# A change to a kernel

A Trainium2 kernel in Tile. Each change is traced through the code before it is run; then its result is given, and at the end why.

## The inputs

From the reference program:

~~~python
D_MODEL = 1024
BATCH = 1
SEQ = 1024
DEPTH = 1
CTX_LEN = 256
GRID_W = 64
W_LRU = 1024
LRU_HEADS = 16
LRU_HEAD_DIM = W_LRU // LRU_HEADS
CONV_W = 4
LRU_C = 8.0
W_FFT = 512
FFT_GROUPS = 4
FFT_GROUP_DIM = W_FFT // FFT_GROUPS
W_POOL = 512
POOL_WINDOWS = (2, 4, 8, 16)
POOL_GROUPS = len(POOL_WINDOWS)
POOL_GROUP_DIM = W_POOL // POOL_GROUPS
N_BRANCH = 3
IN_COLS = 2 * W_LRU + 2 * W_FFT + 2 * W_POOL + N_BRANCH * D_MODEL
SPLIT_POINTS = tuple(int(v) for v in np.cumsum([W_LRU, W_LRU, W_FFT, W_FFT, W_POOL, W_POOL]))
RMS_EPS = 1e-6
POS_BASE = 10000.0
kernel_name = "hybrid_rglru_fourier_pool_dit"
_first_inputs = setup_inputs
_narrow_inputs = setup_inputs
~~~

The reference program's inputs, by name, type and shape:

~~~text
x: float32 [1, 1024, 1024]
c: float32 [1, 1024]
ctx: float32 [1, 256, 1024]
c_ctx: float32 [1024]
norm_g: float32 [1, 1024]
ada_w: float32 [1, 1024, 3072]
ada_b: float32 [1, 3072]
w_in: float32 [1, 1024, 7168]
conv_w: float32 [1, 4, 1024]
conv_b: float32 [1, 1024]
lru_wa: float32 [1, 2, 16, 64, 64]
lru_ba: float32 [1, 2, 1024]
lru_wx: float32 [1, 2, 16, 64, 64]
lru_bx: float32 [1, 2, 1024]
lru_lam: float32 [1, 2, 1024]
fft_w: float32 [1, 4, 128, 128]
pool_w: float32 [1, 4, 128, 128]
pool_scale: float32 [1, 512]
proj_a: float32 [1, 1024, 1024]
proj_b: float32 [1, 512, 1024]
proj_c: float32 [1, 512, 1024]
w_out: float32 [1, 1024, 1024]
final_g: float32 [1024]
~~~

## The kernel

This version passes the check below. Parts that the changes do not touch are left out, as marked.

~~~python
from contextlib import ExitStack
import concourse.bass as bass
import concourse.tile as tile
from concourse import mybir
from concourse._compat import with_exitstack
F32 = mybir.dt.float32
F32R = mybir.dt.float32r
AF = mybir.ActivationFunctionType
ALU = mybir.AluOpType
D = 1024
T = 1024
TC = 256
NK = 8
HALF = 512
EPS = 1e-6
WINS = (2, 4, 8, 16)
O_NG, O_AB, O_CW, O_CB, O_BA, O_BX, O_LAM, O_PS = 0, 8, 32, 64, 72, 88, 104, 120
N_SMALL = 124
B_ULRU, B_ZLRU, B_UF, B_ZF, B_UP, B_ZP, B_G = 0, 8, 16, 20, 24, 28, 32
@with_exitstack
def tile_hybrid_mixer(
# ... lines 22 to 41 left out
    k_row: bass.AP,
    k_col: bass.AP,
    out: bass.AP,
    dbg=None,
):
# ... lines 47 to 69 stand in the diff
        return pacc.tile([128, 1024], F32, tag="acc", name=name)
# ... lines 71 to 79 stand in the diff
    def f(t):
        return t.bitcast(F32)
    def act(o, i, func=AF.Identity, **kw):
        S.activation(out=o, in_=i, func=func, **kw)
    def tt(o, a, b, op):
        V.tensor_tensor(o, a, b, op=op)
    def stt(o, a, s, b, op0, op1, **kw):
        V.scalar_tensor_tensor(o, a, s, b, op0=op0, op1=op1, **kw)
    def dump(name, ap):
        if dbg is not None and name in dbg:
            SP.dma_start(out=dbg[name], in_=ap)
    def split(hi, lo, src, eng="act", low="dve"):
        if eng == "act":
            S.copy(hi, src)
        elif eng == "pool":
            G.tensor_scalar(hi, src, 1.0, 0.0, op0=ALU.mult, op1=ALU.add)
        else:
            V.tensor_copy(hi, src)
        (G if low == "pool" else V).tensor_tensor(lo, src, f(hi), op=ALU.subtract)
    class Weight:
# ... lines 100 to 107 left out
        def low(self, eng):
            eng.tensor_tensor(self.lo, self.raw, f(self.hi), op=ALU.subtract)
            self.raw = None
        def ready(self, eng="act", low="dve"):
            if self.raw is not None:
                self.mk()
                split(self.hi, self.lo, self.raw, eng, low)
                self.raw = None
            return self
    class Queue:
# ... lines 118 to 120 left out
        def load(self, n):
            while len(self.made) < min(n, len(self.items)):
                key, src, shape, two = self.items[len(self.made)]
                self.made.append((key, Weight(key, src, shape, two)))
        def start(self):
            self.load(self.AHEAD)
        def get(self, key):
            for k, w in self.made:
                if k == key:
                    return w
            raise KeyError(key)
        def take(self, key, eng="act", ahead=1, low="dve"):
            assert self.items[self.pos][0] == key, (key, self.items[self.pos][0])
            self.load(self.pos + 1 + max(self.AHEAD, ahead))
            w = self.made[self.pos][1].ready(eng, low)
            for n in range(ahead):
                if self.pos + 1 + n < len(self.made):
                    self.made[self.pos + 1 + n][1].ready(eng, low)
            self.made[self.pos] = (key, None)
            self.pos += 1
            return w
    def mm3(o, pairs, first=True, last=True):
        n = len(pairs)
        for i, (wh, wl, xh, xl) in enumerate(pairs):
            PE.matmul(out=o, lhsT=wl, rhs=xh, start=first and i == 0, stop=False)
            PE.matmul(out=o, lhsT=wh, rhs=xl, start=False, stop=False)
            PE.matmul(out=o, lhsT=wh, rhs=xh, start=False, stop=last and i == n - 1)
    sml = const.tile([128, N_SMALL], F32, name="sml")
# ... lines 149 to 157 left out
    c8 = sc[:, 48:64]
    c4 = sc[:, 64:80]
    tmp = [sc[:, 80 + 16 * i:96 + 16 * i] for i in range(4)]
    rss = sc[:, 144:160]
    ht = {}
    ch = [None] * 2
    cl = [None] * 2
    def hs(k, h):
        return ht[k, h][:, 0:HALF], ht[k, h][:, HALF:T]
    def proj_half(o, w, h, ks=range(NK), **kw):
        mm3(o[:, h * HALF:(h + 1) * HALF],
            [(w.hi[:, k, :], w.lo[:, k, :]) + hs(k, h) for k in ks], **kw)
# ... lines 170 to 172 left out
    def item(key):
# ... lines 174 to 177 left out
        n = int(key[-1])
        if key[:-1] == "bd":
            return key, bdw[n], (128, 4, 128), True
        if key[:-1] == "pa":
            return key, pa[n], KK, False
# ... lines 183 to 190 stand in the diff
    with tc.manual_schedule():
        later = []
        def flush():
            todo = later[:]
            later.clear()
            for t in todo:
                t()
# ... lines 198 to 201 left out
        act(rss[:, 0:1], eps, AF.Exp)
        SP.dma_start(out=sml, in_=small)
        SP.dma_start(out=edge, in_=k_edge)
        SP.dma_start(out=pos, in_=k_pos)
        xt = [f4(f"x{k}") for k in range(NK)]
# ... lines 207 to 215 stand in the diff
        SP.dma_start(out=sb[0], in_=cc[0:1, :].to_broadcast([128, 1024]))
        load_ada(0)
        wt["u0"] = Weight("wu0", in_block(B_ULRU))
        load_ada(1)
        wt["z0"] = Weight("wz0", in_block(B_ZLRU))
        load_ada(2)
# ... lines 222 to 228 stand in the diff
            v = xt[k][:, h0 * HALF:h1 * HALF].rearrange("p (r c) -> p r c", c=64)
            m = (h1 - h0) * n
            if k < 4:
                e = pos[:, k * 16 + h0 * n:k * 16 + h1 * n].unsqueeze(2).to_broadcast([128, m, 64])
# ... lines 233 to 241 stand in the diff
        def warm_up(n):
            for _ in range(n):
                PE.matmul(out=pre_ps[:, 0:512], lhsT=warm[:, 0:128], rhs=warm, start=True, stop=True)
        def rstd_part(vs, pss):
            for v, ps in zip(vs, pss):
                act(v, ps, AF.Ln, scale=1.0 / D, bias=eps)
            for v in vs:
                act(v, v, AF.Exp, scale=-0.5)
        def dot_v(t, v, dst):
# ... lines 251 to 264 left out
        def xr(k, sl, eng):
            eng.tensor_tensor(xt[k][:, sl], xt[k][:, sl], rstd[:, sl], op=ALU.mult)
        def h_hi(k):
            sc_, sh_ = gsc[0][:, k:k + 1], shc[0][:, k:k + 1]
            for h in range(2):
                act(hs(k, h)[0], xt[k][:, H[h]], bias=sh_, scale=sc_)
            for h in range(2):
                act(xt[k][:, H[h]], xt[k][:, H[h]], bias=sh_, scale=sc_)
        def h_lo(k, eng):
# ... lines 274 to 286 stand in the diff
        def ctx_dot(m, eng):
            k, is_sh = m // 2, m % 2
            eng(ada_t.pop(k if is_sh else 8 + k), 1, (shc if is_sh else gsc)[1][:, k:k + 1])
        lam = sml[:, O_LAM:O_LAM + 16]
        t0, t1, t2, t3 = tmp
# ... lines 292 to 310 left out
        ps = [sm("ss0"), sm("ss1")]
# ... lines 312 to 333 left out
        V.tensor_copy(wt["u0"].mk(), wt["u0"].raw)
# ... lines 335 to 344 left out
        fix(1, 0)
        xr(1, FULL, V)
        xr(2, FULL, G)
        wt["z1"].ready("pool", "pool")
# ... lines 349 to 355 stand in the diff
        mod(2)
        h_lo(1, V)
        wave(1, ("u0", "z0"))
# ... lines 359 to 370 stand in the diff
            new_h(k)
            h_hi(k)
            if k < NK - 1:
                mod(k + 1)
# ... lines 375 to 394 left out
        psc = sm("ssc")
        rc = rstd[:, 0:TC]
        sq = junkg[0]
        def ctx_square():
            for i in range(2):
                act(junkg[i], cx[i].rearrange("p k t -> p (k t)"), AF.Square)
            G.tensor_tensor(sq, sq, junkg[1], op=ALU.add)
            for n in (2 * TC, TC):
                G.tensor_tensor(sq[:, 0:n], sq[:, 0:n], sq[:, n:2 * n], op=ALU.add)
        def ctx_sum():
            PE.matmul(out=psc[:, 0:TC], lhsT=ones, rhs=sq[:, 0:TC], start=True, stop=True)
        def ctx_scale(k):
            fix(k, 1)
            v = cx[k // 4][:, k % 4, :]
            stt(v, v, gsc[1][:, k:k + 1], rc, ALU.mult, ALU.mult)
            act(ch[k // 4][:, k % 4, :], v, bias=shc[1][:, k:k + 1])
        def ctx_low(k):
            v = cx[k // 4][:, k % 4, :]
            stt(cl[k // 4][:, k % 4, :], v, shc[1][:, k:k + 1], f(ch[k // 4])[:, k % 4, :], ALU.add, ALU.subtract)
        A = {}
        def preload(func):
            act(rss[:, 0:1], eps, func)
        def U(j, eng="pool", low="dve"):
            w = wt[f"u{j}"] = queue.take(f"u{j}", eng, 2, low)
            pacc_t[f"u{j}"] = acc(f"u{j}")
            for h in range(2):
                proj_half(pacc_t[f"u{j}"], w, h)
        def C(j):
            w = wt.pop(f"u{j}")
            o = pacc_t[f"c{j}"] = sm(f"c{j}")
            mm3(o[:, 0:TC], [(w.hi[:, k, :], w.lo[:, k, :], ch[k // 4][:, k % 4, :], cl[k // 4][:, k % 4, :])
                             for k in range(NK)])
        def Z(j, eng="pool"):
            w = queue.take(f"z{j}", eng)
            pacc_t[f"z{j}"] = acc(f"z{j}")
# ... lines 430 to 566 stand in the diff
            stt(t, t, 1.0, sbg, ALU.mult, ALU.mult, accum_out=gtc[:, d:d + 1])
            tt(gtc[:, d:d + 1], gtc[:, d:d + 1], sml[:, O_AB + 16 + d:O_AB + 17 + d], ALU.add)
        ops = {}
# ... lines 570 to 581 stand in the diff
            tt(a, c, a, ALU.subtract)
            tt(c, c, b, ALU.subtract)
            tt(d, d, c, ALU.subtract)
        def op_split(kk, eng="dve", low="pool"):
            for nm, src in zip(("T3", "T1", "T2", "T4"), quarters.pop(kk)):
# ... lines 587 to 622 stand in the diff
            def prep(self, i):
                x11, x12 = (self.raw[0][:, sl] for sl in H)
                x21, x22 = (self.raw[1][:, sl] for sl in H)
                if i == 0:
# ... lines 627 to 635 left out
                elif i == 4:
                    src = x12
                    G.tensor_tensor(src, src, self.s, op=ALU.subtract)
                elif i == 5:
                    src = x21
# ... lines 641 to 650 stand in the diff
                     for kk in range(4)])
            def evac(self, i):
                ps = self.ps.pop(i)[:, 0:HALF]
                if i < 2:
                    t = self.t[i] = f2(f"c{self.n}_{i}")
# ... lines 656 to 703 stand in the diff
                V.tensor_copy(u[:, 512:513], ue[:, 256:257])
                keep(f"UF{g}", u)
            return [sums, differences, cosines, sines]
        def pool(g, u):
            w = WINS[g]
            hw = w // 2
            st = [u]
# ... lines 711 to 719 stand in the diff
                return go
            def tail():
                cur = st[-1]
                sf = p1.tile([128, 16], F32, tag="t1", name=f"sf{g}")
# ... lines 724 to 731 left out
                if hw > 1:
                    ro = 15 + sum(x // 2 - 1 for x in WINS[:g])
                    tt(q[:, T - hw + 1:T], sf[:, 1:hw], edge[:, ro:ro + hw - 1], ALU.mult)
                    tt(q[:, T - hw + 1:T], q[:, T - hw + 1:T], u[:, T - hw + 1:T], ALU.subtract)
# ... lines 736 to 750 stand in the diff
                pairs.append(Pair(len(pairs), *todo[len(pairs)]))
            return pairs[n]
        def prep_to(n):
            nonlocal done
# ... lines 755 to 784 stand in the diff
        def y_split(j):
            yh[j], yl[j] = r4(f"yh{j}"), r4(f"yl{j}")
            split(yh[j], yl[j], yf[j])
# ... lines 788 to 803 stand in the diff
                if i == 0:
                    queue2.start()
                if i == 3:
                    queue2.get("pa0").ready()
                for j in ((0,), (1, 2), (3,), (4,), (5,))[i - 2] if i > 1 else ():
                    y_split(j)
# ... lines 810 to 823 stand in the diff
                    mm3(o[:, H[h]], [(w.hi[:, k, :], w.lo[:, k, :], yh[k][:, H[h]], yl[k][:, H[h]]) for k in ks],
                        first=0 in ks, last=NK - 1 in ks)
            flush()
            tt(g, g, o, ALU.mult)
        tabs = {}
        TW = (774, 1024, 512)
        def load_tabs():
            off = 0
            for n, wd in enumerate(TW):
                lo = f4(f"tf{n}", (128, wd))
                SP.dma_start(out=lo, in_=k_tab[:, off:off + wd])
                tabs[n] = lo
                off += wd
# ... lines 837 to 843 stand in the diff
                n, sl = 0, slice(b * 258, (b + 1) * 258)
            elif cls < 3:
                n, sl = 1, slice((cls - 1) * 512 + b * 256, (cls - 1) * 512 + (b + 1) * 256)
            else:
                n, sl = 2, slice(b * 256, (b + 1) * 256)
# ... lines 849 to 855 left out
        def group_dft():
            cg, fw = pq["cg"], pq["fw"]
            pq["h"], pq["l"] = [], []
            for n in range(2):
                ps = sm(f"pq{n}")
                PE.matmul(out=ps, lhsT=cg[:, n * 128:(n + 1) * 128], rhs=fw, start=True, stop=True)
                hi, lo = r2(f"pqh{n}"), r2(f"pql{n}")
# ... lines 863 to 866 left out
        def load_fold(g):
            w = fetch(f"UF{g}", f4(f"fo{g}"))
            fh, fl = r4(f"fh{g}"), r4(f"fl{g}")
            ex = p1.tile([128, 2, 128], F32R, tag="t1", name=f"ex{g}")
# ... lines 871 to 875 left out
        def S1(g):
            fh, fl, ex = ff.pop(("f", g))
            o, o2 = acc(f"s1_{g}"), sm(f"s1e_{g}")
            for b in range(8):
                n = b // 4
                ph, pl = pq["h"][n][:, g * 128:(g + 1) * 128], pq["l"][n][:, g * 128:(g + 1) * 128]
                sl = slice(b * 128, (b + 1) * 128)
# ... lines 883 to 885 left out
            ah, al = r4(f"ah{g}"), r4(f"al{g}")
            split(ah, al, o)
            xe = p1.tile([128, 2, 128], F32R, tag="t1", name=f"xe{g}")
            split(xe[:, 0, :], xe[:, 1, :], o2[:, 0:128])
# ... lines 890 to 902 stand in the diff
                    prs.append((ah[:, sl], al[:, sl]) + table(cls, b))
                if cls == 0:
# ... lines 905 to 913 stand in the diff
            cv = c[:, 0:512].rearrange("p (k e) -> p k e", e=2)
            tt(cv, cv, sv, ALU.add)
            z = fetch(f"ZF{g}", f4(f"zf{g}"))
            tt(y[:, 0:512], y[:, 0:512], z[:, 0:512], ALU.mult)
# ... lines 918 to 920 left out
        def load_poolw():
            raw = f4("pwf", (128, 512))
# ... lines 923 to 925 left out
        def load_pool(g):
# ... lines 927 to 929 left out
        def MP(g):
            ph, pl = ff.pop(("p", g))
            o = acc(f"mp{g}")
            sl = slice(g * 128, (g + 1) * 128)
# ... lines 934 to 944 left out
        group_dft()
        split_tabs()
        load_poolw()
        load_fold(0)
        def run(keys):
# ... lines 950 to 956 stand in the diff
                sl = slice(h * HALF, (h + 1) * HALF)
                mm3(o[:, sl], [(w.hi[:, g0 + g, :], w.lo[:, g0 + g, :], ys[g][0][:, sl],
                                ys[g][1][:, sl]) for g in range(4)])
        gtb = f4("gtb")
# ... lines 961 to 964 left out
        def gate_row(h):
            ps = sm(f"gt{h}")
            PE.matmul(out=ps, lhsT=ones, rhs=diag[h].rearrange("p d c -> p (d c)"), start=True, stop=True)
            S.copy(gtb[:, H[h]], ps)
        ident = p1.tile([128, 128], F32, tag="t1", name="ident")
        SP.dma_start(out=ident, in_=k_mat[:, 128:256])
# ... lines 971 to 997 left out
                gate_row(d - 4)
            if d > 4:
                load_wo(d - 5)
        mh, ml = [None] * 8, [None] * 8
# ... lines 1002 to 1008 stand in the diff
            woh[k], wol[k] = r4(f"woh{k}"), r4(f"wol{k}")
            split(woh[k], wol[k], raw, "act", "pool")
        for d in range(8):
            if d < 6:
# ... lines 1013 to 1022 left out
            g2, m = gates.pop((2, d)), macc[d]
            tt(g2, g2, o, ALU.mult)
            tt(m, m, g2, ALU.add)
        msplit(7)
        dump("m2", f(ml[7]))
        fgt = f4("fgt")
        SP.dma_start(out=fgt, in_=fg.to_broadcast([128, 1024]))
        colt = f2("colt")
# ... lines 1031 to 1037 stand in the diff
                SP.dma_start(out=er[r * 64:(r + 1) * 64, :],
                             in_=k_row[2 * i + r:2 * i + r + 1, :].to_broadcast([64, 512]))
            G.tensor_tensor(xp[i][:, 0:512], xp[i][:, 0:512], er, op=ALU.add)
            G.tensor_tensor(xp[i][:, 512:1024], xp[i][:, 512:1024], colt, op=ALU.add)
        for i in range(3):
            load_res(i)
        po = {}
        def WO(i, ks, first, last):
            if first:
                po[i] = acc(f"o{i}")
            for h in range(2):
                sl = slice(h * HALF, (h + 1) * HALF)
                mm3(po[i][:, sl], [(mh[k][:, i * 128:(i + 1) * 128], ml[k][:, i * 128:(i + 1) * 128],
                                    woh[k][:, sl], wol[k][:, sl]) for k in ks], first=first, last=last)
        def finish(i):
# ... lines 1053 to 1056 left out
            for h in range(2):
                sl = slice(h * HALF, (h + 1) * HALF)
# ... lines 1059 to 1064 left out
            for h in range(2):
                sl = slice(h * HALF, (h + 1) * HALF)
# ... lines 1067 to 1122 left out
    th = lambda k: 2 * np.pi * ((t * k[None, :]) % 1024) / 1024
    ke, ko = 2 * np.arange(256), 2 * np.arange(256) + 1
    ke0 = 2 * np.arange(258)
    ce = np.cos(th(ke0))
# ... lines 1127 to 1129 left out
    co, se, so = np.cos(th(ko)), np.sin(th(ke)), np.sin(th(ko))
# ... lines 1131 to 1144 left out
    bd = np.zeros((8, 128, 4, 128), np.float32)
# ... lines 1146 to 1171 left out
def kernel(**inputs):
# ... lines 1173 to 1176 left out
    for name, a in zip(_NAMES, _layout(inputs)):
        arrays[f"in_{name}"] = a
        args.append(nc.dram_tensor(f"in_{name}", a.shape, mybir.dt.from_np(a.dtype), kind="ExternalInput").ap())
    args.append(nc.dram_tensor("out", (T, D), F32, kind="ExternalOutput").ap())
# ... lines 1181 to 1184 left out
~~~

## The check

Each version is built for the chip and then run in the instruction-level simulator with its race detector on. The run must end, and the outputs must be finite and agree with the reference within bounds. A version can fail by a data race, a semaphore race, a deadlock, NaN or inf, wrong values, a read of memory that it has not written, or a refusal by the build. The simulator fills memory that was never written with NaN and refuses most reads of bytes that still belong to an earlier tile. Tile gives a tile its slot at its first write; tiles of one tag take their slots in the order in which the code first writes them, while other ready work may be reordered; a deadlock over slots is found when the kernel is built.

## Change 1, to the kernel above

~~~diff
--- before.py
+++ after.py
@@ -47,23 +47,18 @@
     nc = tc.nc
     V, S, G, PE, SP = nc.vector, nc.scalar, nc.gpsimd, nc.tensor, nc.sync
     const = ctx.enter_context(tc.tile_pool(name="const", bufs=1))
-    p4 = ctx.enter_context(tc.tile_pool(name="p4", bufs=37))
-    p5 = ctx.enter_context(tc.tile_pool(name="p5", bufs=9))
-    p2 = ctx.enter_context(tc.tile_pool(name="p2", bufs=4))
+    p4 = ctx.enter_context(tc.tile_pool(name="p4", bufs=46))
+    p2 = ctx.enter_context(tc.tile_pool(name="p2", bufs=8))
     p1 = ctx.enter_context(tc.tile_pool(name="p1", bufs=3))
-    pacc = ctx.enter_context(tc.tile_pool(name="pacc", bufs=3, space=bass.MemoryType.PSUM))
+    pacc = ctx.enter_context(tc.tile_pool(name="pacc", bufs=2, space=bass.MemoryType.PSUM))
     pd = ctx.enter_context(tc.tile_pool(name="pd", bufs=1, space=bass.MemoryType.DRAM))
-    psm = ctx.enter_context(tc.tile_pool(name="psm", bufs=2, space=bass.MemoryType.PSUM))
+    psm = ctx.enter_context(tc.tile_pool(name="psm", bufs=4, space=bass.MemoryType.PSUM))
     def f4(name, shape=(128, 1024)):
         return p4.tile(list(shape), F32, tag="t4", name=name)
-    def f5(name, n=1280):
-        return p5.tile([128, n], F32, tag="t5", name=name)
     def f2(name, shape=(128, 512)):
         return p2.tile(list(shape), F32, tag="t2", name=name)
     def r4(name, shape=(128, 1024)):
         return p4.tile(list(shape), F32R, tag="t4", name=name)
-    def r5(name, n=1280):
-        return p5.tile([128, n], F32R, tag="t5", name=name)
     def r2(name, shape=(128, 512)):
         return p2.tile(list(shape), F32R, tag="t2", name=name)
     def acc(name):
@@ -71,9 +66,10 @@
     def sm(name):
         return psm.tile([128, 512], F32, tag="sm", name=name)
     kept = {}
-    def keep(key, t):
-        d = kept[key] = pd.tile([128, 1024], F32, tag="k_" + key, name="k_" + key)
-        SP.dma_start(out=d, in_=t)
+    def keep(key, t, part=slice(0, 1024)):
+        if key not in kept:
+            kept[key] = pd.tile([128, 1024], F32, tag="k_" + key, name="k_" + key)
+        SP.dma_start(out=kept[key][:, part], in_=t)
     def fetch(key, t):
         SP.dma_start(out=t, in_=kept.pop(key))
         return t
@@ -183,8 +179,7 @@
         if key[:-1] == "pb":
             return key, pb[n], KK, False
         return key, pc[n], KK, False
-    seq = ("u1 z2 z3 bd0 z4 g0 bd1 u2 z5 bd2 u3 z6 bd3 u4 z7 bd4 u5 g1 bd5 u6 g2 bd6 u7 g3 bd7 g4 "
-           "g5").split()
+    seq = "u1 z2 z3 u2 u3 u4 u5 u6 u7".split()
     queue = Queue([item(k) for k in seq])
     seq = ("pa0 pa1 pa2 pa3 pa4 pa5 pa6 pa7 pb0 pb1 pb2 pb3 pc0 pc1 pc2 pc3").split()
     queue2 = Queue([item(k) for k in seq])
@@ -207,9 +202,9 @@
         ada_t = {}
         def load_ada(k):
             for n in (8 + k, k):
-                ada_t[n] = f5(f"ada{n}", 1024) if n in (12, 13, 14, 15) else f4(f"ada{n}")
+                ada_t[n] = f4(f"ada{n}")
                 SP.dma_start(out=ada_t[n], in_=ada[n])
-        sb = [f5("sb0", 1024), f5("sb1", 1024)]
+        sb = [f4("sb0"), f4("sb1")]
         wt = {}
         for k in range(NK):
             SP.dma_start(out=xt[k], in_=xT[k])
@@ -222,7 +217,6 @@
         wt["z1"] = Weight("wz1", in_block(B_ZLRU + 1))
         load_ada(3)
         SP.dma_start(out=sb[1], in_=cc[1:2, :].to_broadcast([128, 1024]))
-        load_ada(4)
         cx = []
         def add_pos(k, h0=0, h1=2):
             n = HALF // 64
@@ -233,9 +227,9 @@
             else:
                 e = pos[:, 64 + (k - 4) * 64:64 + (k - 3) * 64].unsqueeze(1).to_broadcast([128, m, 64])
             V.tensor_tensor(v, v, e, op=ALU.add)
-        rstd = f5("rstd", 1024)
+        rstd = f4("rstd")
         junk = p2.tile([128, 1024], mybir.dt.bfloat16, tag="t2", name="junk")
-        junkg = [f5("junkg0", 1024), f5("junkg1", 1024)]
+        junkg = [f4("junkg0"), f4("junkg1")]
         pre_ps = acc("warm")
         H = [slice(0, HALF), slice(HALF, T)]
         FULL = slice(0, T)
@@ -274,13 +268,16 @@
             for h in range(2):
                 hi, lo = hs(k, h)
                 eng.tensor_tensor(lo, xt[k][:, H[h]], f(hi), op=ALU.subtract)
+            keep(f"x{k}", xt[k])
         def wave(k, names):
             for n in range(3):
                 for nm in names:
                     w, o = wt[nm], pacc_t[nm]
                     for h in range(2):
-                        PE.matmul(out=o[:, H[h]], lhsT=(w.lo if n == 1 else w.hi)[:, k, :], rhs=hs(k, h)[n // 2],
+                        PE.matmul(out=bank(o, h), lhsT=(w.lo if n == 1 else w.hi)[:, k, :], rhs=hs(k, h)[n // 2],
                                   start=k == 0 and n == 0, stop=k == NK - 1 and n == 2)
+        def bank(o, h):
+            return o[h] if isinstance(o, list) else o[:, H[h]]
         def new_h(k):
             for h in range(2):
                 ht[k, h] = r4(f"h{k}_{h}")
@@ -349,7 +346,7 @@
         for k in range(3, NK):
             xr(k, FULL, G)
         h_lo(0, V)
-        pacc_t = {"u0": acc("u0"), "z0": acc("z0"), "z1": acc("z1")}
+        pacc_t = {"u0": acc("u0"), "z0": acc("z0"), "z1": [sm("z1a"), sm("z1b")]}
         wave(0, ("u0", "z0"))
         new_h(1)
         h_hi(1)
@@ -359,12 +356,11 @@
         wave(0, ("z1",))
         wave(1, ("z1",))
         act(sb[1], sb[1], AF.Silu)
-        load_ada(5)
         dots = list(range(16))
         for k in range(2, NK):
-            if k + 4 < NK:
-                load_ada(k + 4)
-            if k == 4:
+            if k + 2 < NK:
+                load_ada(k + 2)
+            if k == 6:
                 for i in range(2):
                     cx.append(f4(f"cx{i}", (128, 4, TC)))
                     SP.dma_start(out=cx[i], in_=cT[i])
@@ -430,137 +426,152 @@
             for h in range(2):
                 proj_half(pacc_t[f"z{j}"], w, h)
         def ZA(j):
-            A["sz", j] = f4(f"sz{j}")
-            act(A["sz", j], pacc_t.pop(f"z{j}"), AF.Silu)
-        def conv_center(j, o, ps, n):
-            act(o, ps[:, 0:n], bias=sml[:, O_CB + j:O_CB + j + 1], scale=sml[:, O_CW + 16 + j:O_CW + 17 + j])
-        def conv_taps(j, o, ps, n):
-            cw = lambda i: sml[:, O_CW + i * 8 + j:O_CW + i * 8 + j + 1]
-            stt(o[:, 2:n], ps[:, 0:n - 2], cw(0), o[:, 2:n], ALU.mult, ALU.add)
-            stt(o[:, 1:n], ps[:, 0:n - 1], cw(1), o[:, 1:n], ALU.mult, ALU.add)
-            stt(o[:, 0:n - 1], ps[:, 1:n], cw(3), o[:, 0:n - 1], ALU.mult, ALU.add)
-        def CVL0(j):
-            A["xc", j] = f5(f"xc{j}")
-            conv_center(j, A["xc", j][:, TC:], pacc_t[f"u{j}"], T)
-        def CVL1(j):
-            conv_taps(j, A["xc", j][:, TC:], pacc_t.pop(f"u{j}"), T)
-        def CVL(j):
-            CVL0(j)
-            CVL1(j)
+            z = f4(f"sz{j}")
+            o = pacc_t.pop(f"z{j}")
+            if isinstance(o, list):
+                for h in range(2):
+                    act(z[:, H[h]], o[h], AF.Silu)
+            else:
+                act(z, o, AF.Silu)
+            keep(f"z{j}", z)
+        def conv_center(j, o, u, n):
+            act(o, u[:, 0:n], bias=sml[:, O_CB + j:O_CB + j + 1], scale=sml[:, O_CW + 16 + j:O_CW + 17 + j])
+        def conv_tap(j, o, u, n, i):
+            cw = sml[:, O_CW + i * 8 + j:O_CW + i * 8 + j + 1]
+            if i < 2:
+                stt(o[:, 2 - i:n], u[:, 0:n - 2 + i], cw, o[:, 2 - i:n], ALU.mult, ALU.add)
+            else:
+                stt(o[:, 0:n - 1], u[:, 1:n], cw, o[:, 0:n - 1], ALU.mult, ALU.add)
+        def conv(j, u):
+            xc = A["xc", j] = f4(f"xc{j}")
+            def last():
+                conv_tap(j, xc, u, T, 3)
+                if j % 2:
+                    keep(f"xc{j}", A.pop(("xc", j)))
+            return [lambda: conv_center(j, xc, u, T), lambda: conv_tap(j, xc, u, T, 0),
+                    lambda: conv_tap(j, xc, u, T, 1), last]
+        xcc = [f4(f"xcc{i}") for i in range(2)]
+        kxcc = pd.tile([128, 2048], F32, tag="k_xcc", name="k_xcc")
         def CVC(j):
-            xc = A["xc", j]
-            ps = pacc_t.pop(f"c{j}")
-            conv_center(j, xc[:, 0:TC], ps, TC)
-            conv_taps(j, xc[:, 0:TC], ps, TC)
-            xh, xl = A["xh", j], A["xl", j] = r5(f"xh{j}"), r5(f"xl{j}")
-            split(xh, xl, xc, "dve")
-        def CV(j):
-            CVL(j)
-            CVC(j)
-        def BD(j):
-            w = queue.take(f"bd{j}", "pool")
-            xh, xl = A.pop(("xh", j)), A.pop(("xl", j))
-            small_ps = None
-            for m, (dr, kind) in enumerate(((0, "r"), (0, "i"), (1, "r"), (1, "i"))):
-                o = acc(f"bd{j}_{m}")
-                if m % 2 == 0:
-                    small_ps = sm(f"bdc{j}_{m}")
-                oc = small_ps[:, (m % 2) * TC:(m % 2 + 1) * TC]
-                for lo, hi, dst in ((TC, TC + HALF, o[:, 0:HALF]), (TC + HALF, TC + T, o[:, HALF:T]), (0, TC, oc)):
-                    mm3(dst, [(w.hi[:, m, :], w.lo[:, m, :], xh[:, lo:hi], xl[:, lo:hi])])
-                g = A[kind, j, dr] = f5(f"{kind}{j}_{dr}")
-                bcol = (O_BA if kind == "r" else O_BX) + dr * 8 + j
-                bias = sml[:, bcol:bcol + 1]
-                lat = g[:, TC:] if dr == 0 else g[:, 0:T]
-                cxt = g[:, 0:TC] if dr == 0 else g[:, T:]
-                act(lat, o, AF.Sigmoid, bias=bias)
-                act(cxt, oc, AF.Sigmoid, bias=bias)
-        def IX(j):
-            xc = A.pop(("xc", j))
-            i0, i1 = A["i", j, 0], A["i", j, 1]
-            G.tensor_tensor(i0, i0, xc, op=ALU.mult)
-            G.tensor_tensor(i1[:, 0:T], i1[:, 0:T], xc[:, TC:], op=ALU.mult)
-            G.tensor_tensor(i1[:, T:], i1[:, T:], xc[:, 0:TC], op=ALU.mult)
-        def EXP(j):
-            for dr in range(2):
-                a = A["a", j, dr] = f5(f"a{j}_{dr}")
-                r = A["r", j, dr]
-                act(a, r, AF.Exp, scale=c8[:, dr * 8 + j:dr * 8 + j + 1])
-                act(r, r, AF.Tanh, scale=c4[:, dr * 8 + j:dr * 8 + j + 1])
-        def SQ(j):
-            for dr in range(2):
-                r = A["r", j, dr]
+            o = xcc[j // 4][:, (j % 4) * TC:(j % 4 + 1) * TC]
+            u = pacc_t.pop(f"c{j}")
+            conv_center(j, o, u, TC)
+            for i in (0, 1, 3):
+                conv_tap(j, o, u, TC, i)
+            if j % 4 == 3:
+                SP.dma_start(out=kxcc[:, (j // 4) * T:(j // 4 + 1) * T], in_=xcc[j // 4])
+        GATES = ((0, "r"), (1, "r"), (0, "i"), (1, "i"))
+        def lru(j):
+            t = {}
+            def weight(dr, kind):
+                n = 2 * dr + (kind == "i")
+                return t["wh"][:, n, :], t["wl"][:, n, :]
+            def bias(dr, kind):
+                b = (O_BA if kind == "r" else O_BX) + dr * 8 + j
+                return sml[:, b:b + 1]
+            def col(v, dr):
+                return v[:, dr * 8 + j:dr * 8 + j + 1]
+            def load():
+                xc = t["xc"] = A.pop(("xc", j)) if j % 2 == 0 else fetch(f"xc{j}", f4(f"xc{j}"))
+                t["xcc"] = p1.tile([128, TC], F32, tag="t1", name=f"xcc{j}")
+                SP.dma_start(out=t["xcc"], in_=kxcc[:, j * TC:(j + 1) * TC])
+                t["wf"] = f2(f"bd{j}_f", (128, 4, 128))
+                SP.dma_start(out=t["wf"], in_=bdw[j])
+                t["xh"], t["xl"] = r4(f"xh{j}"), r4(f"xl{j}")
+                split(t["xh"], t["xl"], xc, "act", "pool")
+            def split_small():
+                x = t["xs"] = r2(f"xs{j}")
+                split(x[:, 0:TC], x[:, TC:], t["xcc"], "dve")
+                t["wh"], t["wl"] = r2(f"bd{j}_h", (128, 4, 128)), r2(f"bd{j}_l", (128, 4, 128))
+                split(t["wh"], t["wl"], t.pop("wf"), "act")
+            def gates_c():
+                o = t["oc"] = acc(f"bdc{j}")
+                x = t.pop("xs")
+                for n, (dr, kind) in enumerate(GATES):
+                    mm3(o[:, n * TC:(n + 1) * TC], [weight(dr, kind) + (x[:, 0:TC], x[:, TC:])])
+            def gate(dr, kind):
+                o = t["o", kind] = acc(f"bd{kind}{j}_{dr}")
+                for h in range(2):
+                    mm3(o[:, H[h]], [weight(dr, kind) + (t["xh"][:, H[h]], t["xl"][:, H[h]])])
+            def sigmoid(dr, kind):
+                g = t[kind] = f4(f"{kind}{j}_{dr}")
+                act(g, t.pop(("o", kind)), AF.Sigmoid, bias=bias(dr, kind))
+            def sigmoid_c():
+                g, o = t["gc"], t.pop("oc")
+                for n, (dr, kind) in enumerate(GATES):
+                    act(g[:, n * TC:(n + 1) * TC], o[:, n * TC:(n + 1) * TC], AF.Sigmoid, bias=bias(dr, kind))
+            def p2():
+                gates_c()
+                preload(AF.Sigmoid)
+            def p3():
+                t["gc"] = f4(f"gc{j}")
+                sigmoid_c()
+                gate(0, "r")
+            def p4():
+                sigmoid(0, "r")
+                gate(0, "i")
+            def p5():
+                sigmoid(0, "i")
+                i = t["gc"][:, 2 * TC:].rearrange("p (d t) -> p d t", d=2)
+                tt(i, i, t.pop("xcc").unsqueeze(1).to_broadcast([128, 2, TC]), ALU.mult)
+            def exp(dr):
+                a = t["a"] = f4(f"a{j}_{dr}")
+                r = t["r"]
+                act(a, r, AF.Exp, scale=col(c8, dr))
+                act(r, r, AF.Tanh, scale=col(c4, dr))
+                G.tensor_tensor(t["i"], t["i"], t["xc"], op=ALU.mult)
+            def p6():
+                a, r = f2(f"ac{j}"), t["gc"]
+                t["ac"] = a
+                for dr in range(2):
+                    sl = slice(dr * TC, (dr + 1) * TC)
+                    act(a[:, sl], r[:, sl], AF.Exp, scale=col(c8, dr))
+                    act(r[:, sl], r[:, sl], AF.Tanh, scale=col(c4, dr))
+                exp(0)
+            def p7():
+                r = t["gc"][:, 0:2 * TC]
                 act(r, r, AF.Sqrt)
-        def BB(j, dr):
-            a, r, i = A["a", j, dr], A["r", j, dr], A["i", j, dr]
-            stt(r, a, 1.0, r, ALU.add, ALU.mult)
-            tt(r, r, i, ALU.mult)
-        def SCAN(j, dr):
-            a, b, o = A.pop(("a", j, dr)), A.pop(("r", j, dr)), A["i", j, dr]
-            if dr:
-                a, b, o = a[:, ::-1], b[:, ::-1], o[:, ::-1]
-            V.tensor_tensor_scan(o, a, b, 0.0, op0=ALU.mult, op1=ALU.add)
-        def Y(j):
-            h = A.pop(("i", j, 0))[:, TC:]
-            y = A["y", j] = A.pop(("sz", j))
-            tt(h, h, A.pop(("i", j, 1))[:, 0:T], ALU.add)
-            tt(y, y, h, ALU.mult)
-            keep(f"y{j}", A.pop(("y", j)))
-        def gate_evac(b, d):
-            def e(o):
-                g = f4(f"g{b}_{d}")
-                act(g, o, AF.Sigmoid)
-                keep(f"g{b}_{d}", g)
-            return e
-        def P(key, evac, eng="act", low="dve"):
-            w = queue.take(key, eng, 1, low)
-            o = acc(key)
-            for h in range(2):
-                proj_half(o, w, h)
-            flush()
-            evac(o)
-        ctx_square()
-        ZA(0)
-        U(1, "pool", "pool")
-        ctx_sum()
-        ZA(1)
-        rstd_part([rc], [psc[:, 0:TC]])
-        CVL0(0)
-        ch[:] = [r4(f"ch{i}", (128, 4, TC)) for i in range(2)]
-        cl[:] = [r4(f"cl{i}", (128, 4, TC)) for i in range(2)]
-        while dots:
-            ctx_dot(dots.pop(0), dot_v)
-        for k in range(NK):
-            ctx_scale(k)
-            if k:
-                ctx_low(k - 1)
-        ctx_low(NK - 1)
-        Z(2)
-        CVL1(0)
-        C(0)
-        C(1)
-        ZA(2)
-        CVC(0)
-        CVL(1)
-        CVC(1)
-        Z(3)
-        preload(AF.Sigmoid)
-        BD(0)
-        EXP(0)
-        IX(0)
-        SQ(0)
-        ZA(3)
-        Z(4)
-        BB(0, 0)
-        SCAN(0, 0)
-        BB(0, 1)
-        SCAN(0, 1)
-        P("g0", gate_evac(0, 0), "pool", "pool")
-        Y(0)
-        BD(1)
+                act(t["r"], t["r"], AF.Sqrt)
+            def p8():
+                a, r, i = t["ac"], t["gc"][:, 0:2 * TC], t["gc"][:, 2 * TC:]
+                stt(r, a, 1.0, r, ALU.add, ALU.mult)
+                tt(r, r, i, ALU.mult)
+                V.tensor_tensor_scan(i[:, 0:TC], a[:, 0:TC], r[:, 0:TC], 0.0, op0=ALU.mult, op1=ALU.add)
+                V.tensor_tensor_scan(i[:, TC:][:, ::-1], a[:, TC:][:, ::-1], r[:, TC:][:, ::-1], 0.0,
+                                     op0=ALU.mult, op1=ALU.add)
+                t["s"] = i[:, TC - 1:TC], i[:, TC:TC + 1]
+            def bb(dr):
+                a, r, i = t["a"], t["r"], t["i"]
+                stt(r, a, 1.0, r, ALU.add, ALU.mult)
+                tt(r, r, i, ALU.mult)
+            def scan(dr):
+                a, b, o = t.pop("a"), t.pop("r"), t.pop("i")
+                t["h", dr] = o
+                if dr:
+                    a, b, o = a[:, ::-1], b[:, ::-1], o[:, ::-1]
+                V.tensor_tensor_scan(o, a, b, t["s"][dr], op0=ALU.mult, op1=ALU.add)
+            def p10():
+                scan(0)
+                gate(1, "r")
+                preload(AF.Sigmoid)
+            def p11():
+                sigmoid(1, "r")
+                gate(1, "i")
+            def p13():
+                exp(1)
+                t.pop("xc")
+                t["z"] = fetch(f"z{j}", f4(f"z{j}"))
+            def p17():
+                G.tensor_tensor(t["h", 0], t["h", 0], t["h", 1], op=ALU.add)
+            def p18():
+                y = t.pop("z")
+                tt(y, y, t["h", 0], ALU.mult)
+                keep(f"y{j}", y)
+            return [load, split_small, p2, p3, p4, p5, p6, p7, p8, lambda: bb(0), p10, p11, lambda: sigmoid(1, "i"), p13,
+                    lambda: act(t["r"], t["r"], AF.Sqrt), lambda: bb(1), lambda: scan(1), p17, p18]
         adg = {}
         def gate_load(d):
-            adg[d] = f5(f"adg{d}", 1024)
+            adg[d] = f4(f"adg{d}")
             SP.dma_start(out=adg[d], in_=ada[16 + d])
         def gate_dot(d):
             t = adg.pop(d)
@@ -570,12 +581,9 @@
         for kk in range(4):
             ops["Y11", kk], ops["Y21", kk], ops["Y22", kk] = hs(kk, 0), hs(kk + 4, 0), hs(kk + 4, 1)
         quarters = {}
-        def op_whole(kk):
-            t = [f4(f"qa{kk}"), f4(f"qb{kk}")]
-            q = quarters[kk] = [t[n // 2][:, H[n % 2]] for n in range(4)]
-            for o, (k, h) in zip(q, ((kk, 1), (kk, 0), (kk + 4, 1), (kk + 4, 0))):
-                hi, lo = hs(k, h)
-                G.tensor_tensor(o, f(hi), f(lo), op=ALU.add)
+        def op_load(kk):
+            a, c = (fetch(f"x{k}", f4(f"x{k}w")) for k in (kk, kk + 4))
+            quarters[kk] = a[:, H[1]], a[:, H[0]], c[:, H[1]], c[:, H[0]]
         def op_sums(kk):
             a, b, c, d = quarters[kk]
             tt(b, a, b, ALU.subtract)
@@ -587,36 +595,53 @@
                 t = r4(f"{nm}_{kk}")
                 ops[nm, kk] = t[:, 0:HALF], t[:, HALF:T]
                 split(t[:, 0:HALF], t[:, HALF:T], src, eng, low)
-        for j in range(2, 8):
-            EXP(j - 1)
-            IX(j - 1)
-            SQ(j - 1)
-            U(j)
-            if j > 5:
-                op_sums(j - 6)
-                op_split(j - 6)
-            BB(j - 1, 0)
-            SCAN(j - 1, 0)
+        def run_all(pieces):
+            for p in pieces:
+                p()
+        ctx_square()
+        ZA(0)
+        U(1, "pool", "pool")
+        ctx_sum()
+        ZA(1)
+        rstd_part([rc], [psc[:, 0:TC]])
+        cv0 = conv(0, pacc_t["u0"])
+        cv0[0]()
+        ch[:] = [r4(f"ch{i}", (128, 4, TC)) for i in range(2)]
+        cl[:] = [r4(f"cl{i}", (128, 4, TC)) for i in range(2)]
+        while dots:
+            ctx_dot(dots.pop(0), dot_v)
+        for k in range(NK):
+            ctx_scale(k)
+            if k:
+                ctx_low(k - 1)
+        ctx_low(NK - 1)
+        run_all(cv0[1:])
+        Z(2)
+        C(0)
+        C(1)
+        ZA(2)
+        run_all(conv(1, pacc_t["u1"]))
+        op_load(0)
+        op_sums(0)
+        op_split(0, "act")
+        CVC(0)
+        CVC(1)
+        Z(3)
+        for j in range(2, NK):
+            if j < 5:
+                op_load(j - 1)
+                op_sums(j - 1)
+                op_split(j - 1, "act")
+            wt[f"u{j}"] = queue.take(f"u{j}", "act", 1)
             C(j)
-            CV(j)
-            if j < 6:
-                ZA(j + 2)
-            preload(AF.Sigmoid)
-            BB(j - 1, 1)
-            SCAN(j - 1, 1)
-            if j < 5:
-                Z(j + 3)
-            else:
-                P(f"g{j - 4}", gate_evac(0, j - 4), "pool")
-            Y(j - 1)
-            if j > 4:
-                op_whole(j - 5)
-            BD(j)
+            if j == 2:
+                ZA(3)
+            CVC(j)
         PROD = ("Y11", "T1", "Y21", "T2", "Y22", "T3", "T4")
         class Pair:
             def __init__(self, n, keys, func):
                 self.n, self.keys, self.func = n, keys, func
-                self.raw = [f4(k + "_f") if n else f5(k + "_f", 1024) for k in keys]
+                self.raw = [f4(k + "_f") for k in keys]
                 for t, k in zip(self.raw, keys):
                     SP.dma_start(out=t, in_=item(k)[1].rearrange("p k o -> p (k o)"))
                 self.w, self.ps, self.t = [None] * 7, {}, {}
@@ -641,10 +666,10 @@
                     G.tensor_tensor(src, x11, src, op=ALU.subtract)
                 else:
                     src = x22
-                w = self.w[i] = r5(f"w{self.n}_{i}", 1024)
+                w = self.w[i] = r4(f"w{self.n}_{i}")
                 split(w[:, 0:HALF], w[:, HALF:T], src)
             def product(self, i):
-                ps = self.ps[i] = (sm if i in (1, 4) else acc)(f"p{self.n}_{i}")
+                ps = self.ps[i] = sm(f"p{self.n}_{i}")
                 w, self.w[i] = self.w[i], None
                 mm3(ps[:, 0:HALF],
                     [(w[:, kk * 128:(kk + 1) * 128], w[:, HALF + kk * 128:HALF + (kk + 1) * 128]) + ops[PROD[i], kk]
@@ -656,48 +681,59 @@
                     S.copy(t, ps)
                     return
                 a, d = self.t[0], self.t[1]
+                whole = self.keys[0][0] in "uU"
                 if i == 2:
-                    self.out = [f4(self.keys[0]), f4(self.keys[1])]
-                    tt(self.out[0][:, H[0]], a, ps, ALU.add)
+                    if whole:
+                        self.out = [f4(k) for k in self.keys]
+                        self.part = lambda b, h: self.out[b][:, H[h]]
+                    else:
+                        self.part = lambda b, h: f2(f"{self.keys[b]}_{h}")
+                    o = self.part(0, 0)
+                    tt(o, a, ps, ALU.add)
+                    self.finish(0, 0, o)
                 elif i == 3:
                     tt(a, a, ps, ALU.add)
                     self.t[2] = f2(f"c{self.n}_2")
                     G.tensor_tensor(self.t[2], a, d, op=ALU.add)
                 elif i == 4:
-                    tt(self.out[0][:, H[1]], self.t[2], ps, ALU.add)
-                    self.finish(0)
+                    o = self.part(0, 1)
+                    tt(o, self.t[2], ps, ALU.add)
+                    self.finish(0, 1, o)
                 elif i == 5:
                     tt(a, a, ps, ALU.add)
-                    G.tensor_tensor(self.out[1][:, H[1]], a, d, op=ALU.add)
+                    o = self.part(1, 1)
+                    G.tensor_tensor(o, a, d, op=ALU.add)
+                    self.finish(1, 1, o)
                 else:
-                    tt(self.out[1][:, H[0]], a, ps, ALU.add)
-                    self.finish(1)
-            def finish(self, b):
-                o, key = self.out[b], self.keys[b]
-                if key[:2] == "UF":
-                    extra.extend(fold(int(key[2]), o))
-                elif key[:2] == "UP":
-                    extra.extend(pool(int(key[2]), o))
-                else:
-                    if self.func is not None:
-                        act(o, o, self.func)
-                    keep(key, o)
+                    o = self.part(1, 0)
+                    tt(o, a, ps, ALU.add)
+                    self.finish(1, 0, o)
+            def finish(self, b, h, o):
+                key = self.keys[b]
+                if key[0] in "uU":
+                    if b != h:
+                        return extra.extend({"u": conv, "UF": lambda g, u: fold(g, u),
+                                             "UP": lambda g, u: pool(g, u)}[key[:-1]](int(key[-1]), self.out[b]))
+                    return
+                if self.func is not None:
+                    act(o, o, self.func)
+                keep(key, o, H[h])
         extra = []
         def fold(g, u):
             t = []
             def sums():
-                t.append(f5(f"fold{g}"))
+                t.append(f4(f"fold{g}"))
                 ue = t[0][:, 0:513]
                 tt(ue[:, 1:512], u[:, 1:512], u[:, 1023:512:-1], ALU.add)
                 V.tensor_copy(ue[:, 0:513:512], u[:, 0:513:512])
             def differences():
-                tt(t[0][:, 641:1152], u[:, 1:512], u[:, 1023:512:-1], ALU.subtract)
+                tt(t[0][:, 513:1024], u[:, 1:512], u[:, 1023:512:-1], ALU.subtract)
             def cosines():
                 ue = t[0][:, 0:513]
                 tt(u[:, 0:256], ue[:, 0:256], ue[:, 512:256:-1], ALU.add)
                 tt(u[:, 256:512], ue[:, 0:256], ue[:, 512:256:-1], ALU.subtract)
             def sines():
-                ue, uo = t[0][:, 0:513], t[0][:, 640:1152]
+                ue, uo = t[0][:, 0:513], t[0][:, 512:1024]
                 tt(u[:, 513:768], uo[:, 1:256], uo[:, 511:256:-1], ALU.subtract)
                 tt(u[:, 769:1024], uo[:, 1:256], uo[:, 511:256:-1], ALU.add)
                 V.tensor_copy(u[:, 768:769], uo[:, 256:257])
@@ -711,9 +747,7 @@
             def double(n):
                 def go():
                     cur = st[-1]
-                    nx = f5(f"pd{g}_{n}") if len(st) % 2 else f4(f"pd{g}_{n}")
-                    if len(st) > 2:
-                        nx = st[-2]
+                    nx = st[-2] if len(st) > 2 else f4(f"pd{g}_{n}")
                     tt(nx[:, n:T], cur[:, n:T], cur[:, 0:T - n], ALU.add)
                     V.tensor_copy(nx[:, 0:n], cur[:, 0:n])
                     st.append(nx)
@@ -736,15 +770,13 @@
                 keep(f"UP{g}", q[:, 0:T])
             return [double(2 ** n) for n in range(g + 1)] + [tail]
         todo = []
-        for n in ("F0", "F2", "P0", "P2"):
-            a, b = n, n[0] + str(int(n[1]) + 1)
-            todo.append((("U" + a, "U" + b), None))
-            todo.append((("Z" + a, "Z" + b), AF.Silu))
-        for a, b in zip("g6 h0 h2 h4 h6 i0 i2 i4 i6".split(), "g7 h1 h3 h5 h7 i1 i3 i5 i7".split()):
-            todo.append(((a, b), AF.Sigmoid))
+        for k in ("g0 g2 z4 u2 g4 g6 z6 h0 u4 h2 h4 h6 ZF0 u6 ZF2 ZP0 ZP2 i0 i2 UF0 UF2 UP0 UP2 i4 i6").split():
+            func = {"g": AF.Sigmoid, "h": AF.Sigmoid, "i": AF.Sigmoid, "z": AF.Silu, "Z": AF.Silu}.get(k[0])
+            todo.append(((k, k[:-1] + str(int(k[-1]) + 1)), func))
         pairs = []
         steps = [(n, i) for n in range(len(todo)) for i in range(7)]
-        LOOK = 4
+        LOOK = 3
+        LRU0, LRUN = 2, 18
         done = 0
         def pair(n):
             while len(pairs) < min(len(todo), n + 1):
@@ -755,30 +787,15 @@
             while done < min(len(steps), n):
                 m, q = steps[done]
                 pair(m).prep(q)
-                if q == (3 if m > 6 else 5):
-                    pair(m + 1) if m + 1 < len(todo) else None
+                if q == 4 and m + 1 < len(todo):
+                    pair(m + 1)
                 done += 1
+        at = {}
+        for j in range(NK):
+            for n, p in enumerate(lru(j)):
+                at.setdefault(LRU0 + LRUN * j + n, []).append(p)
         pair(0)
-        op_sums(2)
-        op_split(2, "dve", "dve")
-        EXP(7)
-        IX(7)
-        SQ(7)
-        op_whole(3)
-        queue.get("g5").ready("dve")
-        P("g4", gate_evac(0, 4))
-        op_sums(3)
-        prep_to(1)
-        op_split(3, "dve", "pool")
-        BB(7, 0)
-        SCAN(7, 0)
         prep_to(LOOK)
-        BB(7, 1)
-        SCAN(7, 1)
-        P("g5", gate_evac(0, 5))
-        prep_to(4)
-        for k in range(4):
-            ht.pop((k, 1))
         yf, yh, yl = [None] * 8, [None] * 8, [None] * 8
         def y_load(j):
             yf[j] = fetch(f"y{j}", f4(f"yf{j}"))
@@ -788,16 +805,6 @@
         for st, (n, i) in enumerate(steps):
             prep_to(st + 1 + LOOK)
             pairs[n].product(i)
-            if st == 3:
-                Y(7)
-            if (n, i) == (7, 0):
-                sbg = f5("sbg", 1024)
-                SP.dma_start(out=sbg, in_=cc[0:1, :].to_broadcast([128, 1024]))
-                act(sbg, sbg, AF.Silu)
-            if i == 0 and 7 < n < 16:
-                gate_load(n - 8)
-            if i == 4 and 7 < n < 16:
-                gate_dot(n - 8)
             if n == len(todo) - 1:
                 for j in ((0, 1), (2, 3), (4, 5), (6, 7))[i] if i < 4 else ():
                     y_load(j)
@@ -810,14 +817,17 @@
             if st:
                 m, q = steps[st - 1]
                 pairs[m].evac(q)
+            for p in at.pop(st, ()):
+                p()
             if extra:
                 extra.pop(0)()
+        assert not extra and not at
         pairs[steps[-1][0]].evac(steps[-1][1])
         pairs.clear()
         macc = [None] * 8
         def PA(d):
             w = queue2.take(f"pa{d}")
-            g = macc[d] = fetch(f"g0_{d}" if d < 6 else f"g{d}", f4(f"m{d}"))
+            g = macc[d] = fetch(f"g{d}", f4(f"m{d}"))
             o = acc(f"pa{d}")
             for ks in [(k,) for k in range(NK)] if d == 0 else [range(NK)]:
                 for h in range(2):
@@ -837,7 +847,7 @@
         def split_tabs():
             for n, wd in enumerate(TW):
                 raw = tabs[n]
-                tabs[n] = (r5(f"th{n}", wd), r5(f"tl{n}", wd))
+                tabs[n] = (r4(f"th{n}", (128, wd)), r4(f"tl{n}", (128, wd)))
                 split(*tabs[n], raw)
         def table(cls, b):
             if cls == 0:
@@ -890,13 +900,13 @@
             ff["a", g] = (ah, al, xe)
         ysb, ysc = [None] * 4, [None] * 4
         def bsplit(y, name):
-            h, l = r5(name + "h", 1024), r4(name + "l")
+            h, l = r4(name + "h"), r4(name + "l")
             split(h, l, y)
             return h, l
         def S2(g):
             ah, al, xe = ff.pop(("a", g))
-            o, o2 = acc(f"s2_{g}"), sm(f"s2e_{g}")
-            for cls, dst in ((0, o2[:, 0:258]), (1, o[:, 512:768]), (2, o[:, 0:256]), (3, o[:, 256:512])):
+            ce, co, sv = sm(f"ce{g}"), sm(f"co{g}"), sm(f"sv{g}")
+            for cls, dst in ((0, ce[:, 0:258]), (1, co[:, 0:256]), (2, sv[:, 0:256]), (3, sv[:, 256:512])):
                 prs = []
                 for b in range(2):
                     sl = slice(cls * 256 + b * 128, cls * 256 + (b + 1) * 128)
@@ -905,9 +915,9 @@
                     prs.append((xe[:, 0, :], xe[:, 1, :]) + table(0, 2))
                 mm3(dst, prs)
             c = f4(f"cs{g}")
-            S.copy(c[:, 0:513:2], o2[:, 0:257])
-            S.copy(c[:, 1:512:2], o[:, 512:768])
-            sv = o[:, 0:512].rearrange("p (e k) -> p k e", e=2)
+            S.copy(c[:, 0:513:2], ce[:, 0:257])
+            S.copy(c[:, 1:512:2], co[:, 0:256])
+            sv = sv.rearrange("p (e k) -> p k e", e=2)
             y = f4(f"yb{g}")
             tt(y[:, 0:512].rearrange("p (k e) -> p k e", e=2), c[:, 0:512].rearrange("p (k e) -> p k e", e=2), sv,
                ALU.subtract)
@@ -950,7 +960,14 @@
             for key in keys.split():
                 kind, g = key[:-1], int(key[-1])
                 {"A": PA, "p": load_pool, "s1": S1, "s2": S2, "f": load_fold, "mp": MP}[kind](g)
+        sbg = f4("sbg")
+        SP.dma_start(out=sbg, in_=cc[0:1, :].to_broadcast([128, 1024]))
+        act(sbg, sbg, AF.Silu)
+        for d in range(NK):
+            gate_load(d)
         run("A1 s10 f1 A2 s20 s11 f2 A3 s21 s12 f3 A4 s22 s13 A5 s23 A6 A7")
+        for d in range(NK):
+            gate_dot(d)
         flush()
         def PB(w, ys, o, g0=0):
             for h in range(2):
@@ -1002,7 +1019,7 @@
         def msplit(d):
             m = macc[d]
             macc[d] = None
-            mh[d], ml[d] = r5(f"mh{d}", 1024) if d < 4 else r4(f"mh{d}"), r4(f"ml{d}")
+            mh[d], ml[d] = r4(f"mh{d}"), r4(f"ml{d}")
             split(mh[d], ml[d], m)
         def split_wo(k):
             raw = wol[k]
@@ -1031,7 +1048,7 @@
         SP.dma_start(out=colt, in_=k_col)
         xp = {}
         def load_res(i):
-            xp[i] = f5(f"xr{i}", 1024)
+            xp[i] = f4(f"xr{i}")
             er = f2(f"er{i}")
             SP.dma_start(out=xp[i], in_=xn[i * 128:(i + 1) * 128, :])
             for r in range(2):
~~~

### Trace

1. Hunks in order.
- Pools: `p4` goes from 37 to 46 slots, `p5` is dropped, `p2` goes 4→8, `pacc` 3→2, `psm` 2→4. `f5`/`r5` become `f4`/`r4`.
- `keep` gains `part`.
- `queue` shrinks to `u1 z2 z3 u2..u7`. `load_ada(4)` and `load_ada(5)` move into the k loop.
- `h_lo` stores `x{k}` to DRAM. z1 takes two `sm` banks through `bank`.
- The LRU becomes `lru(j)`, 19 pieces hung on steps by `at`. Convolutions become `conv` and `CVC`, with DRAM tile `kxcc`.
- `op_load` reads `x{k}` back. `Pair` products all use `sm`, and its results are f2 halves or whole f4 tiles. `fold` fits 1024 columns. `todo` has 25 pairs, `LOOK` is 3.
- `sbg`, `gate_load` and `gate_dot` move around `run("A1 ...")`.
- `S2` takes three `sm` banks.

2. Space. Before: 37·4096 + 9·5120 + 4·2048 = 151552 + 46080 + 8192 = 205824 bytes. After: 46·4096 + 8·2048 = 188416 + 16384 = 204800 bytes, which is 1024 less. The new `t1` tile `xcc{j}` is 1024 bytes, the size of `ex`. PSUM: 2·2 + 4 = 8 banks, as before. This fits.

3. PSUM slots at the start. The acc order is warm, u0, z0, u1, z2, z3. u1 takes z0's slot after `ZA(0)`, and z2 takes u0's after `run_all(cv0[1:])`, which stands before `Z(2)`. In sm: ss0, ss1, z1a, z1b, ssc, c0, c1; ssc and c0 reuse ss0 and ss1. In the step loop `gates_c` and each `gate` hold one acc each and are drained by the next piece. No cycle.

4. Do the stored values match? `h_hi` rewrites xt in place, `h_lo` reads it, and `keep(f"x{k}", xt[k])` follows. `op_load` gives a[H1], a[H0], c[H1], c[H0], the order of the removed loop's (kk,1), (kk,0), (kk+4,1), (kk+4,0). `op_load(0)` plus j=2,3,4 cover kk 0..3. The values match.

5. Is every LRU input ready? Load j stands at step 2+18j.
- xc0 is in `A`; xc1 is stored before the loop and fetched at step 20.
- Pair 3 (u2, u3) spans steps 21..27. `finish(0,1)` fires at st 26 and the pieces run at 26..29. u3's run at 30..33. Loads are at 38 and 56.
- Pair 8 ends at 62, its loads are at 74 and 92. Pair 13 ends at 97, its loads are at 110 and 128.
- z4 and z6 are pairs 2 and 6, earlier than their use.
- The last piece is at 2+126+18 = 146, below 175. Piece 18 of j and load of j+1 share a step, in the order j, j+1.

The UP3 pieces end near 167, so `assert not extra and not at` holds.

6. LRU arithmetic. Context gates sit in `gc` as r0 r1 i0 i1. The forward scan leaves its last state in column TC-1, the reversed scan in column TC of the i half. `t["s"]` picks those, and `scan(dr)` takes them as SBUF initial scalars. This agrees with the old single scan over context plus latent.

7. `fold`: differences write 513:1024, 511 columns. `uo` starts at 512, so uo[1] is column 513. uo[0] aliases ue[512] but is never read. Consistent. `S2`: sv holds classes 2 and 3 in one bank, and each `tt` has at most one PSUM input, which the Trainium skill's PSUM page allows.

8. t4 slots in the step loop. Y11, Y21 and Y22 keep 12 tiles; T1..T4 keep 16: together 28. Tightest trip, st 29: w29..w32 is 4, raws of pairs 4 and 5 are 4, lru(1) holds xh, xl, xc, gc, r, i, a, which is 7, and out0, out1, xc2 are 3. The total is 46, exactly the bufs. st 64 and st 99 give the same. The lines that make `self.s` are left out; on what is printed this just fits.

9. t2 slots: at `split_small` wf, xs, wh, wl, plus c0, c1, c2 of a pair: 7 of 8, with `self.s` and the f2 halves not counted. Fits on the printed lines.

10. t4 slots in the DFT phase. `sbg` and `gate_load(0..7)` write nine t4 tiles before `run(...)`, and their last readers, `gate_dot(d)`, stand after it. In the old code these were f5 tiles, used up inside the step loop. Are 46 slots enough with nine held?
- `yh`/`yl` are read by every `PA` up to A7: 16.
- Tables `th`/`tl` for three widths are read by every `S2` up to s23: 6.
- `sbg` and adg0..7: 9. The base is 31.

11. Middle trip, s22 (after A4, f3 already loaded).
- macc 0..4: 5, giving 36.
- Split results of `bsplit` for g=0 and 1, two each: 4, giving 40 (the storing lines are left out, but `PB` reads `ys[g][0]` and `ys[g][1]` later).
- ah, al of group 2: 2, giving 42.
- fh, fl of group 3, waiting for s13: 2, giving 44.
- `cs2`, `yb2` and `zf2` are all live inside `S2`: 3, giving 47.
- `take("pa4", ahead=1)` has also made pa5 ready, hi and low of 1024 columns: 49 or more, before further queue2 raws and the pool weight.

The limit is 46, so the count exceeds it by at least three. The old code spread the same set, less the nine, over 37 + 9 slots.

12. Trip A5: 31 + macc 6 + three split pairs 6 + ah, al of group 3 2 + pa5 2 = 47, again over, without the prefetched pa6. Two different points exceed the pool, so one miscounted tile does not save it.

13. Can the waiting tile get a slot? The tables are released by s23, yh/yl by A7, adg by `gate_dot`. All stand later in code. `gate_dot` itself needs no new slot, and is a VectorE instruction behind the `tt`s of `S2` in the same queue. The kernel runs under `tc.manual_schedule()`, so it appears to keep the written order. Only a scheduler that pulls the dots forward past the blocked `S2` would free the nine. VectorE is strict FIFO by the Trainium skill's TensorE page, so once the streams are emitted in code order the wait is circular.

14. Weighing. Data flow, PSUM banks, space and operands close. The step loop is at exactly 46. The nine adaptive-gate tiles held across `run(...)` push t4 to 49 or more against 46, with every release behind the blocked write. The forecast is a slot deadlock found at build. The residual doubt is whether ready `gate_dot` work may be moved ahead.

Verdict before the run: it deadlocks (chance of passing: 30 in 100).

### Result

The version deadlocked.

~~~text
DeadlockException: Deadlock detected!
Tile al3_6434 (needed by I-6436, InstTensorTensor from kernel.py::94) is waiting for a slot of tag 't4' of pool 'p4' (bufs=46); all of that tag's slots are held by adg0_5883, adg1_5885, adg2_5887, adg3_5889, adg4_5891, adg5_5893, adg6_5895, adg7_5897, ah3_6433, b0h_6102, b0l_6103, b1h_6251, b1l_6252, b2h_6400, b2l_6401, m0_5781, m1_5905, m2_6010, m3_6159, m4_6308, pa6_f_6302, pwh_5865, pwl_5866, sbg_5880, th0_5851, th1_5855, th2_5859, tl0_5852, tl1_5856, tl2_5860, yh0_5652, yh1_5682, yh2_5686, yh3_5708, yh4_5728, yh5_5749, yh6_5763, yh7_5767, yl0_5653, yl1_5683, yl2_5687, yl3_5709, yl4_5729, y [cut]
If the tiles on a line above must be live at the same time, raise bufs= for their tag or give some of them another tag.
  line 1198, in kernel: with tile.TileContext(nc) as tc:
~~~

## Trying a fix

Step 10 found it: `sbg` and `adg0` to `adg7`, nine of the 46 `t4` holders, stay live across `run(...)`. The message stops at `al3`, in `S1(3)`, just after `s22`. The repair must let `run(...)` finish before those nine are written; the holder list is cut.

~~~diff
--- before.py
+++ after.py
@@ -961,4 +961,5 @@
                 kind, g = key[:-1], int(key[-1])
                 {"A": PA, "p": load_pool, "s1": S1, "s2": S2, "f": load_fold, "mp": MP}[kind](g)
+        run("A1 s10 f1 A2 s20 s11 f2 A3 s21 s12 f3 A4 s22 s13 A5 s23 A6 A7")
         sbg = f4("sbg")
         SP.dma_start(out=sbg, in_=cc[0:1, :].to_broadcast([128, 1024]))
@@ -966,5 +967,4 @@
         for d in range(NK):
             gate_load(d)
-        run("A1 s10 f1 A2 s20 s11 f2 A3 s21 s12 f3 A4 s22 s13 A5 s23 A6 A7")
         for d in range(NK):
             gate_dot(d)
~~~

During `run(...)` the tiles are again those of the old kernel, which fitted 37 + 9 slots, so 46 should hold them. Afterwards `yh`, `yl` and the tables are free, leaving room for nine; `gtc` is still filled before the printed `gate_row` calls. The remaining risk is a second deadlock that this one hid, likely over the two `acc` slots, formerly three, in the left-out lines of the later phases. Chance of passing: 80 in 100.

The patched version passed the check.

The run confirms that taking the nine tiles out of `run(...)` clears the deadlock, and that two `acc` slots suffice later; the patched version was not run on a chip. The patch cures the fault for the check. It gives up the early `gate_load` calls, which change 1 placed before `run(...)`. Calling `gate_dot(d)` in the `gate_load(d)` loop before `run(...)` is another place, untried. It too would keep the nine tiles from being held across `run(...)`, so the try's "must" is too strong.

## Why change 1 failed

The rule is that of a shared slot tag: a first write that finds every slot of the tag held waits until some holder has had its last use, and if every such last use must itself wait for that write, the build finds a deadlock. That a slot is taken at the first write, and that a deadlock over slots is found when the kernel is built, comes from the check's text on slots. Before the change the gate tiles had slots in `p5`, and each was loaded and dotted within one pair of the step loop, before the DFT phase began.

On a chip. The build stops while the instructions are being ordered, so no program exists and nothing reaches a chip.

The trace in hindsight. The forecast of a slot deadlock was right. Step 10 decided it: nine tiles held across `run(...)`, with their last readers after it.

Step 11 is false in "49 or more" at s22. b2h and b2l are among the holders, so s22 got its slots; the block is at s13, one slot short at that write, 47 against 46. It added tiles that need not be live together: `yb2` and `zf2` are first written after the matmuls that read ah and al of group 2 last. Counting fh, fl of group 3 and pa5's hi and low as made by then is right in code order, but none of them is in the list at the stop, likely because TensorE, their last reader, ran on. `pwh`, `pwl` and `pa6_f` are in the list; step 11 named the raws and the pool weight but did not count them.

Step 12's count at A5 was not tested, since the build stops before A5's `m5` gets a slot; it too leaves out `pwh` and `pwl`. Its "Two different points exceed the pool" is false, because s22 got its slots. Step 13's "blocked `S2`" and step 14's "49 or more" repeat the error of step 11: the blocked write is in `S1(3)`.

Step 13's order under `tc.manual_schedule()` was an inference. The message agrees with it, as no dot had released its tile. The patched version leaves the code of steps 8 and 9 as it is and passes, so the step loop fits in both tags.

To carry over. When tiles move from a separate tag into a shared one, list every live tile at each first write between their load and their last read, including weights and raw prefetches. Under `tc.manual_schedule()`, loads hoisted before a phase, with readers after it on an engine whose order is kept, hold their slots at least until that engine has issued its part of the phase.
